# A change to a kernel

A Trainium2 kernel in raw Bass. Each change is traced through the code before it is run; then its result is given, and at the end why.

## The inputs

From the reference program:

~~~python
D_MODEL = 1024
BATCH = 1
SEQ = 128
DEPTH = 2
DEC_BATCH = 1
DEC_SEQ = 128
PAST_LEN = 128
GRID_W = 64
N_MIXERS = 2
EPS = 1e-6
D_RNN = 1280
LRU_BLOCKS = 16
LRU_BLOCK = D_RNN // LRU_BLOCKS
CONV_W = 4
CONV_LEFT = 2
LRU_C = 8.0
N_HEADS = 8
HEAD_DIM = 64
V_DIM = 2 * HEAD_DIM
QK_W = N_HEADS * 2 * HEAD_DIM
ROPE_PAIRS = HEAD_DIM // 4
ROPE_THETA = 10000.0
Q_BLOCK = 128
N_EXPERTS = 64
N_GROUPS = 8
TOPK_GROUPS = 4
TOP_K = 8
D_EXPERT = 256
D_SHARED = 256
ROUTED_SCALE = 2.5
kernel_name = 'hybrid_rglru_diffattn_moe_diffusion_step'
_drawn_inputs = setup_inputs
def setup_inputs(seed: int = 0) -> dict:
    key = jax.random.key(seed)
    ks = jax.random.split(key, 32)
    n_lru = (DEPTH + N_MIXERS - 1) // N_MIXERS
    n_attn = DEPTH // N_MIXERS
    D = D_MODEL
    def nrm(k, shape, scale):
        return jax.random.normal(k, shape, jnp.float32) * scale
    u = jax.random.uniform(ks[15], (n_lru, 2, D_RNN), jnp.float32, 0.9, 0.999)
    return {
        'x_prompt': nrm(ks[0], (BATCH, SEQ, D), 1.0),
        'x_sample': nrm(ks[1], (DEC_BATCH, DEC_SEQ, D), 1.0),
        'c': nrm(ks[2], (DEC_BATCH, D), 1.0),
        'state_lru': nrm(ks[3], (DEC_BATCH, n_lru, 2, D_RNN), 0.5),
        'cache_k': nrm(ks[4], (DEC_BATCH, n_attn, PAST_LEN, N_HEADS, 2 * HEAD_DIM), 1.0),
        'cache_v': nrm(ks[5], (DEC_BATCH, n_attn, PAST_LEN, N_HEADS, V_DIM), 1.0),
        'c_ctx': nrm(ks[6], (D,), 1.0),
        'mod_w': nrm(ks[7], (DEPTH, D, 6 * D), 0.5 * D ** -0.5),
        'mod_b': nrm(ks[8], (DEPTH, 6 * D), 0.02),
        'norm_g': 1.0 + nrm(ks[9], (DEPTH, 4, D), 0.05),
        'lru_w_in': nrm(ks[10], (n_lru, D, 2 * D_RNN), D ** -0.5),
        'lru_conv_w': nrm(ks[11], (n_lru, CONV_W, D_RNN), CONV_W ** -0.5),
        'lru_conv_b': nrm(ks[12], (n_lru, D_RNN), 0.02),
        'lru_gate_w': nrm(ks[13], (n_lru, 2, 2, LRU_BLOCKS, LRU_BLOCK, LRU_BLOCK), LRU_BLOCK ** -0.5),
        'lru_gate_b': nrm(ks[14], (n_lru, 2, 2, D_RNN), 0.1),
        'lru_lambda': jnp.log(u) - jnp.log1p(-u),
        'lru_w_out': nrm(ks[16], (n_lru, D_RNN, D), D_RNN ** -0.5),
        'attn_w_qkv': nrm(ks[17], (n_attn, D, 3 * QK_W), D ** -0.5),
        'attn_lambda': nrm(ks[18], (n_attn, 4, HEAD_DIM), 0.1),
        'attn_subln': 1.0 + nrm(ks[19], (n_attn, V_DIM), 0.05),
        'attn_w_o': nrm(ks[20], (n_attn, N_HEADS * V_DIM, D), (N_HEADS * V_DIM) ** -0.5),
        'moe_router': nrm(ks[21], (DEPTH, D, N_EXPERTS), D ** -0.5),
        'moe_router_bias': nrm(ks[22], (DEPTH, N_EXPERTS), 0.01),
        'moe_w_gate': nrm(ks[23], (DEPTH, N_EXPERTS, D, D_EXPERT), D ** -0.5),
        'moe_w_up': nrm(ks[24], (DEPTH, N_EXPERTS, D, D_EXPERT), D ** -0.5),
        'moe_w_down': nrm(ks[25], (DEPTH, N_EXPERTS, D_EXPERT, D), D_EXPERT ** -0.5),
        'shared_w_gate': nrm(ks[26], (DEPTH, D, D_SHARED), D ** -0.5),
        'shared_w_up': nrm(ks[27], (DEPTH, D, D_SHARED), D ** -0.5),
        'shared_w_down': nrm(ks[28], (DEPTH, D_SHARED, D), D_SHARED ** -0.5),
    }
def setup_inputs(seed=0):
    import zlib
    import numpy as np
    out = dict(_drawn_inputs(seed))
    spreads = {}
    factors = {}
    for name, (base, spread) in spreads.items():
        noise = np.random.default_rng([zlib.crc32(name.encode()), seed]).standard_normal(out[name].shape)
        drawn = base * np.exp(spread * noise) if base else spread * noise
        out[name] = __import__('jax').numpy.asarray(drawn.astype(out[name].dtype))
    for name, factor in factors.items():
        out[name] = (out[name] * factor).astype(out[name].dtype)
    return out
~~~

## The kernel

This version passes the check below. Parts that the changes do not touch are left out, as marked.

~~~python
import itertools
import math
from collections import namedtuple
from contextlib import ExitStack
import numpy as np
import concourse.bass as bass
from concourse import mybir
F32 = mybir.dt.float32
I32 = mybir.dt.int32
U32 = mybir.dt.uint32
BF16 = mybir.dt.bfloat16
ALU = mybir.AluOpType
ACT = mybir.ActivationFunctionType
AX = mybir.AxisListType.X
P = 128
NS = 2
T = NS * P
D = 1024
KD = D // P
R = 1280
KR = R // P
BLK = 80
HALF = 640
H = 8
HD = 64
# ... lines 26 to 29 left out
SLOTS = 64
XITEMS = T * 8 // SLOTS
RING = 4
GATE_SLOTS, DOWN_SLOTS = RING + 2, RING + 1
GATE_LOADS = (E - RING) // GATE_SLOTS + 1
DOWN_LOADS = (E - RING) // DOWN_SLOTS + 1
STATIC = GATE_SLOTS
BODY = "ABABABDB"
ROUNDS = 3
PASSES = 2 + ROUNDS * len(BODY)
COLS = 4 * PASSES
ITEMS = COLS + 2 * XITEMS
# ... lines 42 to 45 left out
MIDDLE = PASSES - len(BODY)
# ... lines 47 to 55 left out
    for _ in range(ROUNDS):
# ... lines 57 to 70 left out
MB = 512
# ... lines 72 to 91 left out
C_ID, C_TRI, C_ONE, C_IOTA, C_E, C_EPS, C_COS, C_SIN = 0, 128, 256, 384, 448, 449, 450, 514
# ... lines 93 to 128 left out
vecs_turned vecs_ready cond_ready mod_summed mod_act mod_dve mod_done early_ready dve_step act_step
rms_in xn_ready xT_turned hT_dve hT_act end_gate_loaded gains_ready rows_turned rows_copied gains_stored gains_loaded
# ... lines 131 to 137 stand in the diff
sc_done nm_ready p_ready w_ready wt_turned wt_ready pv_done o_copied o_squared o_rms o_normed oT_turned
oT_act oT_dve caches_stored outputs_stored
""".split()
PAIR_SEMAPHORES = """
s_ready gathered xg_act xg_dve gu_done silu_ready h_ready h_turned hT_ready down_done
# ... lines 143 to 152 left out
        self.eng, self.sem, self.n = eng, sem, 0
    def keep(self, ins):
        ins.then_inc(self.sem, 1)
        self.n += 1
    def settle(self):
        self.eng.wait_ge(self.sem, self.n)
# ... lines 159 to 165 left out
def trunk(nc, a, outs, gains):
    y_prompt, y_sample, new_state, new_k, new_v = outs
    ctx = ExitStack()
    with ctx:
# ... lines 170 to 173 left out
        extra = [namedtuple("Extra", ["loaded"] + PAIR_SEMAPHORES)(
            *[sem[f"x{L}_{n}"] for n in ["loaded"] + PAIR_SEMAPHORES]) for L in (0, 1)]
# ... lines 176 to 181 left out
        junk = sb("junk", [P, D])
        rows = sb("rows", [P, 4, P])
# ... lines 184 to 194 left out
        PS = ctx.enter_context(nc.psum_tensor("PS", [P, 8, 512], F32))
        ident, tri, ones = con[:, C_ID:C_ID + P], con[:, C_TRI:C_TRI + P], con[:, C_ONE:C_ONE + P]
# ... lines 197 to 224 left out
        Qs = [[Q[:, k, :] for k in range(KR)],
              [ggb_flat[:, k * T:(k + 1) * T] for k in range(KD)]
              + [junk[:, k * T:(k + 1) * T] for k in range(KR - KD)]]
        sides = [ring[:, 2 - half, 5120:5120 + 3 * T].rearrange("p (c t) -> p c t", c=3) for half in range(2)]
        mrow_late, mrow_last = (ring[:, q, 4096:6144].rearrange("p (b n) -> p b n", b=4) for q in (0, 3))
        both16 = sb("both16", [P, P])
        sp = both16[:, 0:12 * KR].rearrange("p (i n) -> p i n", i=6)
# ... lines 232 to 246 stand in the diff
        gtop = c(NS, NG, 8)
        gsc, gm8, idxf, gmask = c(NS, NG), c(NS, 8), c(NS, 8), c(NS, NG)
# ... lines 249 to 259 left out
        diag_flat = diag[:, :, :].rearrange("p i n -> p (i n)")
# ... lines 261 to 270 stand in the diff
        c = Carve()
        qkv = c(3, NS, D)
        kv_c = c(2, D)
# ... lines 274 to 296 left out
        GAIN_ROWS = [(0, 32, rows[0:32, 0, :]), (32, 16, lam_flat[0:16, 0:P]), (48, 16, lam_flat[0:16, P:2 * P])]
# ... lines 298 to 314 left out
        for half in range(2):
            cols, hs = slice(half * 512, (half + 1) * 512), slice(half * 4, half * 4 + 4)
# ... lines 317 to 320 left out
        def unit(u):
            half, rest = divmod(u, 4)
# ... lines 323 to 344 left out
        PARTS = {16: ("part2_loaded", 0, [place4[:, 0:2048], place4[:, 2048:4096]]),
                 22: ("part2_loaded", 32, [ring[:, q, 2048:4096] for q in (2, 3)])}
        for at, first_, ms in ((0, 0, (17, 19, 21)), (2, 1, (18, 20, 23))):
# ... lines 348 to 356 left out
        def bc(ap, axis, n):
            v = ap.unsqueeze(axis)
            shape = list(v.shape)
            shape[axis] = n
            return v.to_broadcast(shape)
# ... lines 362 to 403 left out
        def extra_items(eng, count, body):
            with eng.If(count > 0):
                body(0)
                with eng.If(count > 1):
                    with eng.Fori(1, XITEMS) as i:
                        with eng.If(i < count):
# ... lines 410 to 418 stand in the diff
        @block.sync
        def _(eng):
            def load_rows(n, src, k, width):
# ... lines 422 to 431 left out
                for rows_, cols in pieces:
                    eng.dma_start(v[:, rows_, cols], src[:, rows_, cols]).then_inc(done, 16)
# ... lines 434 to 439 left out
            def load_shared_in(w, src, done):
                eng.dma_start(w, src.rearrange("(k p) f -> p k f", p=P)).then_inc(done, 16)
# ... lines 442 to 448 left out
            def refill(L, p):
# ... lines 450 to 475 left out
                eng.wait_ge(s.down_done, 2 * done)
# ... lines 477 to 481 left out
            def extra_loads(L):
                xs = extra[L]
                eng.wait_ge(s.sh_summed, 4 * L + 4)
                count = eng.value_load(xtab[0:1, X_COUNT:X_COUNT + 1], min_val=0, max_val=XITEMS)
                def load_item(i):
                    if not isinstance(i, int):
                        eng.wait_ge(xs.down_done, i * 2)
# ... lines 489 to 493 left out
            def moe_loads(L, first):
# ... lines 495 to 522 left out
                eng.wait_ge(s.xtable_ready, 2 * L + 1)
                for p in range(REFILLS):
                    if p == SHARED_GATE + 1:
                        eng.wait_ge(s.sh_summed, 4 * L + 1)
                        load_shared_in(sh_in_w, a["shared_w_up"][L], s.shared_up_loaded)
                    if p == SHARED_UP + 1:
                        eng.wait_ge(s.sh_summed, 4 * L + 2)
# ... lines 530 to 539 left out
            def load_win(part):
                k = 4 * "AB".index(part)
                src = a["lru_w_in"][0].rearrange("(k p) n -> p k n", p=P)[:, k:k + 4, R:2 * R]
                eng.dma_start(ring_view(f"win{part}", 4, R)[:, :, 0:HALF], src[:, :, 0:HALF])\
                   .then_inc(s.part0_loaded if part == "A" else s.part1_loaded, 16)
# ... lines 545 to 548 left out
            def load_parts(m):
                name, _, views = PARTS[m]
                src = a["mod_w"][1].rearrange("(k p) n -> p k n", p=P)[:, :, (m - 12) * MB:(m - 11) * MB]
# ... lines 552 to 557 left out
            def load_gates(d):
                eng.wait_ge(s.gate_zeroed, d + 1)
                src = a["lru_gate_w"][0, d].rearrange("g (h b) i j -> b i (g h) j", h=2)
                for b in range(8):
                    lo, end = b * BLK, (b + 1) * BLK
# ... lines 563 to 569 left out
            def load_first(m, half):
                src = a["mod_w"][0].rearrange("(k p) n -> p k n", p=P)
                v = ring_view(f"mod{m}", KD, MB)
                cols = slice(256 * half, 256 * half + 256)
# ... lines 574 to 577 left out
            def load_first_win(pieces):
                src = a["lru_w_in"][0].rearrange("(k p) n -> p k n", p=P)[:, 0:4, R:2 * R]
# ... lines 580 to 679 left out
        def _(eng):
# ... lines 681 to 690 left out
            def store_gains(i):
                at, n, src = GAIN_ROWS[i]
# ... lines 693 to 707 left out
        def _(eng):
            def mm(out, lhsT, rhs, first, last):
                return eng.matmul(out, lhsT, rhs, start=first, stop=last, skip_group_check=True)
# ... lines 711 to 721 left out
            def turn_gains(i):
                at, n, _ = GAIN_ROWS[i]
# ... lines 724 to 761 left out
            def win(part, c, k0=0, k1=4):
# ... lines 763 to 767 left out
                for k in range(k0, k1):
                    first, last = part == "A" and k == 0 and c % 2 == 0, part == "B" and k == 3
# ... lines 770 to 803 left out
            def sum_first(m, half):
# ... lines 805 to 811 left out
                cols = slice(256 * half, 256 * half + 256)
# ... lines 813 to 939 left out
            def gather(sg_, j, Sb, ready=None):
                eng.wait_ge(sg_.s_ready, j + 1 if ready is None else ready)
# ... lines 942 to 952 stand in the diff
                eng.wait_ge(sg_.xg_dve, j + 1)
                wait_loaded()
                for k in range(KD):
                    for lo, n, q in places:
# ... lines 957 to 977 left out
            def down(sg_, j, places, wait_loaded):
                eng.wait_ge(sg_.hT_ready, j + 1)
                wait_loaded()
                for half in range(2):
                    for fc in range(2):
                        for lo, n, q in places:
                            at = fc * D + half * 512
                            ins = mm(PS[lo:lo + n, 4 + half, :], hT2[:, fc, lo:lo + n],
                                     down_place(q)[:, at:at + 512], fc == 0, fc == 1)
                    ins.then_inc(sg_.down_done, 1)
            def turn_slots(sg_, item, j, buf):
# ... lines 989 to 1012 stand in the diff
                    def wait_loaded():
# ... lines 1014 to 1024 left out
                def pass_down(p):
# ... lines 1026 to 1029 left out
                    down(s, L * PASSES + p, lanes(p, DOWN_SLOTS), wait_loaded)
# ... lines 1031 to 1042 left out
                router(L, 1).then_inc(s.router_summed, 1)
                def turn_plain(b):
# ... lines 1045 to 1049 left out
                    ins.then_inc(s.xm_turned, 1)
                def shared_in(w, bank, fc, first=0, end=KD):
                    for k in range(first, end):
# ... lines 1053 to 1061 stand in the diff
                for st in range(NS):
                    ins = mm(PS[:, 5, st * E:(st + 1) * E], logitsT[:, st * P:(st + 1) * P],
                             con[:, C_FOLD:C_FOLD + E], True, True)
                ins.then_inc(s.logits_done, 1)
                if not L:
# ... lines 1067 to 1085 stand in the diff
                eng.wait_ge(s.pos_ready, L + 1)
                turn_slots(s, 0, L * PASSES, 0)
                def list_experts():
                    eng.wait_ge(s.plan_dve, PLAN_DVE["cols_ready"] + 4 * L)
                    mm(PS[0:1, 3, 128:128 + COLS], ecol[0:E, :], M[0:E, :], True, True).then_inc(s.plan_pe, 1)
                eng.wait_ge(s.xg_act, L * PASSES + 1)
                eng.wait_ge(s.xg_dve, L * PASSES + 1)
# ... lines 1093 to 1098 left out
                def plan_spread():
# ... lines 1100 to 1104 left out
                    eng.wait_ge(s.xtable_ready, 2 * L + 1)
# ... lines 1106 to 1124 left out
                def shared_down(st):
                    eng.wait_ge(s.shared_down_loaded, 16 * (L + 1))
                    eng.wait_ge(s.sh_h, L + 1)
# ... lines 1128 to 1131 left out
                    ins.then_inc(s.sh_summed, 1)
                def shared_into_hidden(loaded_):
                    eng.wait_ge(loaded_, 16 * (L + 1))
                    shared_in(sh_in_w, 4, 0)
                    shared_in(sh_in_w, 4, 1).then_inc(s.sh_summed, 1)
                def one_pass(p):
                    j, i, item, more = L * PASSES + p, p % 2, 4 * p, p < PASSES - 1
                    first, opens, drained = p == 0, p == 1, p == MIDDLE - 1
# ... lines 1140 to 1152 left out
                    elif not first:
                        pass_gate_up(p)
                        if opens:
                            eng.wait_ge(s.s_ready, L * PASSES + 3)
# ... lines 1157 to 1170 left out
                    if more and not drained:
# ... lines 1172 to 1175 left out
                    if p == EXTRAS:
                        eng.wait_ge(s.xtable_ready, 2 * L + 2)
                    if p == SHARED_GATE:
                        eng.wait_ge(s.sh_silu, L + 1)
                    if p == SHARED_UP:
                        eng.wait_ge(s.sh_h, L + 1)
                    pass_down(p)
                    if drained:
                        for st in range(NS):
                            scatter(s, j, st, i)
                    elif more:
                        turn_slots(s, item + 4, j + 1, 1 - i)
                xs = extra[L]
                def extra_item(i):
# ... lines 1190 to 1198 stand in the diff
                    for k in range(KD):
                        for m, w in enumerate((x_gate_w, x_up_w)):
# ... lines 1201 to 1206 left out
                    for fc in range(2):
                        for half in range(2):
                            at = fc * D + half * 512
                            ins = mm(PS[64 * half:64 * half + 64, 4 + half, :], hT2[:, fc, 64 * half:64 * half + 64],
                                     x_down_w[:, at:at + 512], fc == 0, fc == 1)
# ... lines 1212 to 1224 stand in the diff
                        j = L * PASSES + p
                        count = eng.value_load(xtab[0:1, X_COUNT:X_COUNT + 1], min_val=0, max_val=XITEMS)
                        extra_items(eng, count, extra_item)
# ... lines 1228 to 1234 stand in the diff
                norm_turn(2, b)
            def project(pos, st, first, end):
# ... lines 1237 to 1263 left out
            def score(u):
# ... lines 1265 to 1276 left out
                for hh in range(2):
                    h = h0 + hh
                    for comp in range(2):
                        lo = comp * HD
# ... lines 1281 to 1336 left out
            def wo_last():
                loaded(eng, N_WO + 3)
                w = ring_view(N_WO + 3, 2, D)
                for half in range(2):
                    for st in range(NS):
# ... lines 1342 to 1344 left out
                        ins.then_inc(s.y_done, 1)
# ... lines 1346 to 1420 left out
        def _(eng):
# ... lines 1422 to 1480 left out
            def norm_out(n):
                act.settle()
                for i, bank in enumerate(Y_BANKS):
                    st = bank // 2
                    eng.wait_ge(s.y_done, 4 * (n - 1) + i + 1)
# ... lines 1486 to 1495 left out
            def copy_mods(group):
                eng.wait_ge(s.mod_summed, mod_at(MOD_GROUPS[group][-1]) + 1)
                eng.copy(MOD_ROWS[group], PS[:, MOD_BANKS[group], :]).then_inc(s.mod_act, 1)
# ... lines 1499 to 1567 left out
            def copy_hidden(sg_, j):
                eng.wait_ge(sg_.h_turned, j + 1)
                eng.copy(hT2.rearrange("p f n -> p (f n)"), PS[:, 7, 0:F]).then_inc(sg_.hT_ready, 1)
            def copy_gathered(sg_, j):
# ... lines 1572 to 1585 stand in the diff
                    norm_in(n)
                    copy_mods(7)
                eng.wait_ge(s.router_summed, L + 1)
                if L:
                    eng.wait_ge(s.caches_stored, 48)
                eng.copy(logitsT, PS[:, 4, 0:T]).then_inc(s.router_copied, 1)
                eng.wait_ge(s.logits_done, L + 1)
                eng.activation(scores, PS[:, 5, 0:NS * E].rearrange("p (s e) -> p s e", s=NS), ACT.Sigmoid)\
# ... lines 1594 to 1604 stand in the diff
                def shared_silu():
                    eng.wait_ge(s.sh_summed, 4 * L + 1)
                    eng.activation(shg.rearrange("p c t -> p (c t)"), PS[:, 4, :], ACT.Silu).then_inc(s.sh_silu, 1)
                def copy_plan():
                    eng.wait_ge(s.ppT_turned, L + 1)
                    act.keep(eng.copy(ppT[0:E, :], PS[0:E, 4, 0:T]))
                    eng.copy(combT[0:E, :], PS[0:E, 4, T:2 * T]).then_inc(s.ppT_ready, 1)
                def group(it, last, first=False, drained=False):
                    for i in range(2):
# ... lines 1614 to 1618 left out
                        if isinstance(it, int) and it * 2 + i == SHARED_GATE:
# ... lines 1620 to 1629 stand in the diff
                with eng.Fori(SHARED_GATE // 2 + 1, MIDDLE // 2 - 1) as it:
                    group(it, False)
                group(MIDDLE // 2 - 1, False, drained=True)
                xs = extra[L]
                eng.wait_ge(s.xtable_ready, 2 * L + 2)
                count = eng.value_load(xtab[0:1, X_COUNT:X_COUNT + 1], min_val=0, max_val=XITEMS)
                def extra_item(i):
                    copy_gathered(xs, i)
                    eng.wait_ge(xs.gu_done, i + 1)
                    eng.activation(hE[0:64, :].rearrange("p (c q) -> p q c", c=2),
# ... lines 1640 to 1646 stand in the diff
                    group(it, it == PASSES // 2 - 1)
# ... lines 1648 to 1656 left out
            def copy_turned(g):
                eng.wait_ge(s.qk_turned, g + 1)
                eng.copy(TURNS[g][1], PS[:, 2 + g % 2, :].rearrange("p (h t) -> p h t", h=4)).then_inc(s.qkT_act, 1)
# ... lines 1660 to 1673 left out
            def copy_weights(u):
# ... lines 1675 to 1678 left out
                eng.copy(wmT[:, u % 2, 0:n], PS[:, 6, 0:n]).then_inc(s.wt_ready, 1)
# ... lines 1680 to 1744 left out
        def _(eng):
# ... lines 1746 to 1766 left out
            def copy_gains(i):
                _, n, dst = GAIN_ROWS[i]
# ... lines 1769 to 1810 left out
            def adaln_vectors(first, end):
                lo, hi = 4 * first, 4 * end
# ... lines 1813 to 1823 left out
            def first_quarter(half):
# ... lines 1825 to 1828 left out
                cols = slice(256 * half, 256 * half + 256)
                eng.tensor_copy(MOD_ROWS[0][:, cols], PS[:, FIRST_SUMS[half], cols]).then_inc(s.mod_dve, 1)
# ... lines 1831 to 1834 left out
                lo = 2 * half
# ... lines 1836 to 1906 left out
            def squares(d, first, end):
                for c in range(first, end):
# ... lines 1909 to 1911 left out
                    eng.scalar_tensor_tensor(out=Qs[d][c], in0=sq[:, c % 2, :], scalar=1.0, in1=Qs[d][c],
                                             op0=ALU.add, op1=ALU.mult).then_inc(s.q_ready, 1)
# ... lines 1914 to 1929 left out
            gated_inputs(0)
# ... lines 1931 to 1938 stand in the diff
                scan(1, c)
                dve.settle()
                dve.keep(eng.tensor_tensor(Qs[0][c], IUs[0][:, c, :], IUs[1][:, c, :], ALU.add))
# ... lines 1942 to 1946 left out
            def gate_gain(n):
                L, q = divmod(n, 2)
                eng.tensor_tensor(gg[:, n].rearrange("p s k -> p k s"), modT[:, L, 24 * q + 16:24 * q + 24],
                                  bc(gvec(L, 2 * q + 1), 2, NS), ALU.mult).then_inc(s.gains_ready, 1)
# ... lines 1951 to 1974 left out
            def one_hots(sg_, item, j, buf):
                eng.tensor_tensor(S[buf].rearrange("p s (e n) -> p s e n", e=4),
                                  bc(bc(iota[:, 0:32], 1, 4), 1, NS),
                                  bc(posL[:, bass.ds(item, 4), :].rearrange("p e s -> p s e"), 3, 32),
                                  ALU.is_equal).then_inc(sg_.s_ready, 1)
            def copy_slots(sg_, j, turned_):
# ... lines 1981 to 1988 stand in the diff
                eng.scalar_tensor_tensor(out=hE.rearrange("p (c q) -> p c q", c=2),
# ... lines 1990 to 2018 stand in the diff
                dve.settle()
# ... lines 2020 to 2063 left out
            def moe(L):
# ... lines 2065 to 2078 left out
                def shared_hidden():
                    eng.wait_ge(s.sh_silu, L + 1)
                    eng.wait_ge(s.sh_summed, 4 * L + 2)
                    eng.tensor_tensor(shh.rearrange("p c t -> p (c t)"), shg.rearrange("p c t -> p (c t)"), PS[:, 4, :],
                                      ALU.mult).then_inc(s.sh_h, 1)
# ... lines 2084 to 2090 stand in the diff
                                           ALU.mult))
                dve.settle()
                dve.keep(eng.tensor_scalar(places(0, 2 * STATIC, 0), pp[:, :, 0:STATIC], -1.0, None, ALU.add))
                dve.keep(eng.tensor_scalar(places(0, 2 * STATIC, 1), pp[:, :, 0:STATIC], -33.0, None, ALU.add))
                dve.settle()
                one_hots(s, 0, L * PASSES, 0)
                dve.keep(eng.scalar_tensor_tensor(out=nb[0:E, 0, 8:9], in0=PS[0:E, 5, 0:1], scalar=float(E),
                                                  in1=con[0:E, C_KEY:C_KEY + 1], op0=ALU.mult, op1=ALU.add))
# ... lines 2099 to 2107 stand in the diff
                    gate_gain(n)
                copy_gathered(s, L * PASSES)
# ... lines 2110 to 2126 left out
                eng.tensor_reduce(nb[0:E, 0, 4:5], nb[0:E, 0, 0:4], AX, ALU.add).then_inc(s.plan_dve, 1)
                copy_slots(s, L * PASSES, wT[0])
                eng.wait_ge(s.plan_pe, PLAN_PE["ids_done"] + PLAN_STEPS * L)
                eng.tensor_copy(xtab[0:1, 0:COLS], PS[0:1, 3, 128:128 + COLS]).then_inc(s.xtable_ready, 1)
# ... lines 2131 to 2147 left out
                eng.scalar_tensor_tensor(out=bM[0:E, :], in0=bM[0:E, :], scalar=nb[0:E, 0, 11:12], in1=Mx[0:E, :],
                                         op0=ALU.add, op1=ALU.mult).then_inc(s.plan_dve, 1)
                if L:
                    copy_gains(2)
                def spread_table():
                    table = PS[:, 2, 0:4 * COLS].rearrange("p (s w e) -> p w s e", s=NS, w=2)
                    eng.wait_ge(s.plan_pe, PLAN_PE["table_done"] + PLAN_STEPS * L)
# ... lines 2155 to 2162 stand in the diff
                    dve.keep(eng.tensor_copy(xtab[0:1, X_IDS:X_IDS + XITEMS], PS[0:1, 5, 256:288]))
                    table = PS[:, 5, 288:416].rearrange("p (s w x) -> p w s x", s=NS, w=2)
                    for sub in range(2):
# ... lines 2166 to 2174 stand in the diff
                        item = it * 8 + 4 * i
                        if not (first and i == 0):
                            if not (last and i == 1):
                                one_hots(s, item + 4, j + 1, (i + 1) % 2)
# ... lines 2179 to 2182 left out
                            shared_hidden()
                        if not ((last or drained) and i == 1):
# ... lines 2185 to 2199 stand in the diff
                with eng.Fori(SHARED_UP // 2 + 1, MIDDLE // 2 - 1) as it:
                    group(it, False)
                group(MIDDLE // 2 - 1, False, drained=True)
                xs = extra[L]
                eng.wait_ge(s.xtable_ready, 2 * L + 2)
                count = eng.value_load(xtab[0:1, X_COUNT:X_COUNT + 1], min_val=0, max_val=XITEMS)
                def extra_item(i):
                    for m in range(2):
                        eng.tensor_tensor(S[1][:, :, 64 * m:64 * m + 64].rearrange("p s (e n) -> p s e n", e=2),
                                          bc(bc(iota[:, 0:32], 1, 2), 1, NS),
                                          bc(posL[:, bass.ds(i * 2 + COLS, 2), :].rearrange("p e s -> p s e"), 3, 32),
# ... lines 2211 to 2221 stand in the diff
                                      PS[64:128, 6, 0:F].rearrange("p (q c) -> p q c", c=2), wslot[64:128, 0:1], None,
                                      ALU.mult).then_inc(xs.h_ready, 1)
# ... lines 2224 to 2226 left out
                    eng.wait_ge(xs.hT_ready, i * 3 + 1)
                    for m in range(2):
# ... lines 2229 to 2235 stand in the diff
                copy_gathered(s, L * PASSES + MIDDLE)
                copy_slots(s, L * PASSES + MIDDLE, wT[0])
                for it in range(MIDDLE // 2, PASSES // 2):
                    group(it, it == PASSES // 2 - 1)
                residual(n)
            moe(0)
            def rope_in_place(w, half):
                cols = slice(half * 512, (half + 1) * 512)
                src = qkv[:, w, 1, cols].rearrange("p (h a b j) -> p h a b j", h=H, a=2, b=2)
# ... lines 2245 to 2250 left out
                src = qkv[:, w, 1, cols].rearrange("p (h d) -> p h d", h=H)
                dve.keep(eng.tensor_tensor(src, src, bc(con[:, C_COS:C_COS + HD], 1, H), ALU.mult))
                dve.settle()
                eng.tensor_tensor(qkv[:, w, 1, cols], qkv[:, w, 1, cols], rope, ALU.add).then_inc(s.roped, 1)
# ... lines 2255 to 2394 left out
~~~

## The check

Each version is built for the chip and then run in the instruction-level simulator with its race detector on. The run must end, and the outputs must be finite and agree with the reference within bounds. A version can fail by a data race, a semaphore race, a deadlock, NaN or inf, wrong values, a read of memory that it has not written, or a refusal by the build. The simulator fills memory that was never written with NaN and refuses most reads of bytes that still belong to an earlier tile.

## Change 1, to the kernel above

~~~diff
--- before.py
+++ after.py
@@ -131,7 +131,7 @@
 win_done gelu_ready xr_ready xc_ready gate_summed gates_ready tanh_exp_done q_ready m_ready
 ix_ready u_ready exps_done decay_ready yT_ready wout_half mixer_done
 state_ready router_loaded halves_loaded rms_out x_new
-logits_done scores_ready xm_turned xm_act xm_rest sh_summed sh_silu sh_h router_summed router_copied
+logits_done scores_ready xm_turned xm_act sh_summed sh_silu sh_h router_summed router_copied
 mask_ready ranks_done pos_ready plan_dve plan_pe ppT_turned ppT_ready
 xtable_ready
 y_done qkv_summed qkv_act qkv_dve roped qk_turned qkT_act qkT_dve
@@ -232,15 +232,13 @@
         hl = sb("hl", [P, 2, KR])
         hlT = rows[0:2 * KR, 1, :]
         c = Carve()
-        parts = [junk[:, :].bitcast(BF16), c(D).bitcast(BF16), c(D).bitcast(BF16)]
+        xm = [c(D) for _ in range(NS)]
         xg, hE, hT2 = c(KD, P), c(F), c(2, P)
-        wT32 = c(NS * P)
-        c(D // 2 - NS * P)
-        S = [c(P).bitcast(BF16).rearrange("p (s n) -> p s n", s=NS) for _ in range(2)]
-        wT = [c(P).bitcast(BF16) for _ in range(2)]
+        S = [c(NS, P) for _ in range(2)]
+        wT = [c(NS * P) for _ in range(2)]
         wslot = c(8)
-        posL, com3 = c(ITEMS, NS), c(3 * ITEMS * NS // 2).bitcast(BF16).rearrange("p (s e q) -> p s e q", s=NS, q=3)
-        com_rest = c(NS, COLS)
+        posL, com = c(ITEMS, NS), c(NS, ITEMS)
+        c(ITEMS * NS // 2 + NS * COLS)
         x_down_w = W[:, c.at:c.at + F * D // P]
         shg, shh = c(2, T), c(2, T)
         scores, sel, masked, rep, mask, comb, pp = (c(NS, E) for _ in range(7))
@@ -261,10 +259,7 @@
         sh_in_w = ggb[:, :, :].rearrange("p s n -> p (s n)").rearrange("p (k f) -> p k f", k=KD)
         x_gate_w, x_up_w = (v.rearrange("p a n -> p (a n)") for v in (ggb[:, :, :], hT[:, :, :]))
         sh_down_w = hT[:, :, :].rearrange("p k t -> p (k t)").rearrange("p (c n) -> p c n", c=2)
-        orest = diag_flat[:, 0:D]
-        oparts = [diag_flat[:, D:D + D // 2].bitcast(BF16), diag_flat[:, D + D // 2:2 * D].bitcast(BF16),
-                  rows[:, :, :].rearrange("p i n -> p (i n)").bitcast(BF16)]
-        ident16, minus16 = both16[:, 0:P // 2].bitcast(BF16), both16[:, P // 2:P].bitcast(BF16)
+        out_rows = diag_flat[:, 0:D]
         idx = sb("idx", [P, NS, 8], U32)
         xtab = xtab_place.bitcast(I32)
         X_IDS, X_COUNT = COLS, COLS + XITEMS
@@ -410,9 +405,9 @@
                             body(i)
         def gain_rows(n):
             return gains[16 * n:16 * n + 16, :].rearrange("(s k) p -> s (k p)", s=NS).partition_broadcast(P)
-        def part_rows(part, b):
+        def xm_rows(b):
             st, half = divmod(b, 2)
-            return parts[part][:, st * D:(st + 1) * D].rearrange("p (k q) -> p k q", k=KD)[:, :, half * 64:(half + 1) * 64]
+            return xm[st].rearrange("p (k q) -> p k q", k=KD)[:, :, half * 64:(half + 1) * 64]
         def bank_rows(b):
             return PS[:, XM_BANKS[b], :].rearrange("p (q k) -> p k q", k=KD)
         block = ctx.enter_context(nc.Block())
@@ -942,11 +937,9 @@
                 for half in range(2):
                     for i in range(4):
                         k = half * 4 + i
-                        for part in range(3):
-                            for st in range(NS):
-                                ins = mm(PS[:, 6 + half, i * P:(i + 1) * P],
-                                         parts[part][:, st * D + k * P:st * D + (k + 1) * P], Sb[:, st, :],
-                                         part + st == 0, part + st == 3)
+                        for st in range(NS):
+                            ins = mm(PS[:, 6 + half, i * P:(i + 1) * P],
+                                     xm[st][:, k * P:(k + 1) * P], Sb[:, st, :], st == 0, st == NS - 1)
                     ins.then_inc(sg_.gathered, 1)
             def gate_up(sg_, j, places, wait_loaded, within=None):
                 eng.wait_ge(sg_.xg_act, j + 1)
@@ -989,24 +982,22 @@
                 eng.wait_ge(sg_.s_ready, j + 1)
                 eng.wait_ge(sg_.xg_dve, j + 1)
                 for st in range(NS):
-                    mm(PS[:, 7, 256 + st * P:256 + (st + 1) * P], S[buf][:, st, :], ident16, st == 0, True)
-                    ins = mm(PS[:, 7, 0:12], S[buf][:, st, :],
-                             com3[:, st, bass.ds(item, 4), :].rearrange("p e q -> p (e q)"), False, st == 1)
+                    mm(PS[:, 7, 256 + st * P:256 + (st + 1) * P], S[buf][:, st, :], ident, st == 0, True)
+                    ins = mm(PS[:, 7, 0:4], S[buf][:, st, :], com[:, st, bass.ds(item, 4)], False, st == 1)
                 ins.then_inc(sg_.wT_turned, 1)
             def scatter(sg_, j, st, buf, first=False):
                 eng.wait_ge(sg_.wT_ready, 5 * j + 1)
-                for part in range(3):
-                    eng.wait_ge((sg_.o_act, sg_.o_act, sg_.o_dve)[part], 3 * j + (2, 3, 3)[part])
-                    for half in range(2):
-                        mm(PS[:, 2 * st + half, :], wT[buf][:, st * P:(st + 1) * P],
-                           oparts[part][:, half * 512:(half + 1) * 512], first and part == 0, False)
-            def scatter_whole(sg_, j):
+                for half in range(2):
+                    eng.wait_ge((sg_.o_act, sg_.o_dve)[half], j + 1)
+                    mm(PS[:, 2 * st + half, :], wT[buf][:, st * P:(st + 1) * P],
+                       out_rows[:, half * 512:(half + 1) * 512], first, False)
+            def scatter_whole(sg_, j, buf):
                 eng.wait_ge(sg_.wT_ready, 5 * j + 1)
                 for half in range(2):
-                    eng.wait_ge((sg_.o_act, sg_.o_dve)[half], 3 * j + 3)
+                    eng.wait_ge((sg_.o_act, sg_.o_dve)[half], j + 1)
                     for st in range(NS):
-                        mm(PS[:, 2 * st + half, :], wT32[:, st * P:(st + 1) * P],
-                           orest[:, half * 512:(half + 1) * 512], False, False).then_inc(s.y_done, 1)
+                        mm(PS[:, 2 * st + half, :], wT[buf][:, st * P:(st + 1) * P],
+                           out_rows[:, half * 512:(half + 1) * 512], False, False).then_inc(s.y_done, 1)
             def moe(L):
                 def pass_gate_up(p):
                     j = L * PASSES + p
@@ -1053,9 +1044,6 @@
                         ins = mm(PS[:, bank, fc * T:(fc + 1) * T], w[:, k, fc * P:(fc + 1) * P], hT[:, k, :],
                                  k == 0, k == KD - 1)
                     return ins
-                def rest_in_bank(part, b):
-                    eng.wait_ge(s.xm_act, 12 * L + 4 * part + b + 1)
-                    mm(bank_rows(b), minus16, part_rows(part, b), False, False).then_inc(s.xm_rest, 1)
                 if L:
                     turn_plain(0)
                 eng.wait_ge(s.router_copied, L + 1)
@@ -1067,19 +1055,16 @@
                     eng.wait_ge(s.early_ready, 5)
                 for b in range(L, 4):
                     turn_plain(b)
-                for b in range(4):
-                    rest_in_bank(0, b)
                 if L:
+                    eng.wait_ge(s.scores_ready, L + 1)
                     turn_mods(7)
-                for b in range(4):
-                    rest_in_bank(1, b)
                 eng.wait_ge(s.mask_ready, L + 1)
                 mm(PS[:, 4, 0:E], tri, mask[:, 0, :], True, True)
                 mm(PS[:, 4, E:2 * E], ones, mask[:, 0, :], True, False)
                 mm(PS[:, 4, E:2 * E], tri, mask[:, 1, :], False, True)
                 mm(PS[0:E, 5, 0:1], mask[:, 0, :], ones[:, 0:1], True, False)
                 mm(PS[0:E, 5, 0:1], mask[:, 1, :], ones[:, 0:1], False, True).then_inc(s.ranks_done, 1)
-                eng.wait_ge(s.xm_act, 12 * (L + 1))
+                eng.wait_ge(s.xm_act, 4 * (L + 1))
                 gather(s, L * PASSES, S[0])
                 eng.wait_ge(s.plan_dve, PLAN_DVE["keys_ready"] + 4 * L)
                 mm(PS[0:E, 3, 64:128], ones[0:E, 0:E], key[0:E, :], True, True).then_inc(s.plan_pe, 1)
@@ -1190,9 +1175,8 @@
                     gather(xs, i, S[1], i * 2 + 2)
                     eng.wait_ge(xs.xg_dve, i + 1)
                     for st in range(NS):
-                        mm(PS[:, 7, 256 + st * P:256 + (st + 1) * P], S[1][:, st, :], ident16, st == 0, True)
-                        ins = mm(PS[:, 7, 0:6], S[1][:, st, :],
-                                 com3[:, st, bass.ds(i * 2 + COLS, 2), :].rearrange("p e q -> p (e q)"), False, st == 1)
+                        mm(PS[:, 7, 256 + st * P:256 + (st + 1) * P], S[1][:, st, :], ident, st == 0, True)
+                        ins = mm(PS[:, 7, 0:2], S[1][:, st, :], com[:, st, bass.ds(i * 2 + COLS, 2)], False, st == 1)
                     ins.then_inc(xs.wT_turned, 1)
                     eng.wait_ge(xs.xg_act, i + 1)
                     eng.wait_ge(xs.loaded, i * 48 + 48)
@@ -1212,13 +1196,13 @@
                             if fc:
                                 ins.then_inc(xs.down_done, 1)
                     eng.wait_ge(xs.wT_ready, i * 5 + 1)
-                    eng.wait_ge(xs.o_act, i * 3 + 3)
-                    eng.wait_ge(xs.o_dve, i * 3 + 3)
+                    eng.wait_ge(xs.o_act, i + 1)
+                    eng.wait_ge(xs.o_dve, i + 1)
                     for st in range(NS):
                         for half in range(2):
                             lo = 64 * half
-                            ins = mm(PS[:, 2 * st + half, :], wT32[lo:lo + 64, st * P:(st + 1) * P],
-                                     orest[lo:lo + 64, half * 512:(half + 1) * 512], False, False)
+                            ins = mm(PS[:, 2 * st + half, :], wT[1][lo:lo + 64, st * P:(st + 1) * P],
+                                     out_rows[lo:lo + 64, half * 512:(half + 1) * 512], False, False)
                         ins.then_inc(xs.scattered, 1)
                 for p in range(PASSES):
                     if p == MIDDLE:
@@ -1228,7 +1212,7 @@
                         gather(s, j, S[0])
                         turn_slots(s, 4 * p, j, 0)
                     one_pass(p)
-                scatter_whole(s, (L + 1) * PASSES - 1)
+                scatter_whole(s, (L + 1) * PASSES - 1, 1)
             moe(0)
             sum_mod(16)
             for b in range(4):
@@ -1572,14 +1556,8 @@
                 eng.wait_ge(sg_.gathered, 2 * j + 1)
                 eng.copy(xg[:, 0:4, :].rearrange("p k n -> p (k n)"), PS[:, 6, :]).then_inc(sg_.xg_act, 1)
             def copy_down(sg_, j):
-                for half in range(2):
-                    eng.wait_ge(sg_.down_done, 2 * j + half + 1)
-                    eng.copy(oparts[0][:, half * 512:(half + 1) * 512], PS[:, 4 + half, :]).then_inc(sg_.o_act, 1)
-                eng.wait_ge(sg_.o_dve, 3 * j + 2)
-                eng.copy(oparts[1], orest).then_inc(sg_.o_act, 1)
-            def copy_half_down(sg_, j):
                 eng.wait_ge(sg_.down_done, 2 * j + 1)
-                eng.copy(orest[:, 0:512], PS[:, 4, :]).then_inc(sg_.o_act, 3)
+                eng.copy(out_rows[:, 0:512], PS[:, 4, :]).then_inc(sg_.o_act, 1)
             def moe(L):
                 n = 2 * L + 1
                 if L:
@@ -1594,11 +1572,7 @@
                    .then_inc(s.scores_ready, 1)
                 for b in range(4):
                     eng.wait_ge(s.xm_turned, 4 * L + b + 1)
-                    eng.copy(part_rows(0, b), bank_rows(b)).then_inc(s.xm_act, 1)
-                for part in (1, 2):
-                    for b in range(4):
-                        eng.wait_ge(s.xm_rest, 8 * L + 4 * (part - 1) + b + 1)
-                        eng.copy(part_rows(part, b), bank_rows(b)).then_inc(s.xm_act, 1)
+                    eng.copy(xm_rows(b), bank_rows(b)).then_inc(s.xm_act, 1)
                 act.settle()
                 act.keep(eng.activation(stat[:, 0, 0:1], epsc, ACT.Silu))
                 copy_gathered(s, L * PASSES)
@@ -1620,10 +1594,7 @@
                             shared_silu()
                         if not ((last or drained) and i == 1):
                             copy_gathered(s, j + 1)
-                        if last and i == 1:
-                            copy_half_down(s, j)
-                        else:
-                            copy_down(s, j)
+                        copy_down(s, j)
                 group(0, False, True)
                 for it in range(1, SHARED_GATE // 2 + 1):
                     group(it, False)
@@ -1640,7 +1611,7 @@
                                    PS[0:64, 6, 0:F].rearrange("p (q c) -> p q c", c=2), ACT.Silu)\
                        .then_inc(xs.silu_ready, 1)
                     eng.wait_ge(xs.down_done, i * 2 + 1)
-                    eng.copy(orest[0:64, 0:512], PS[0:64, 4, :]).then_inc(xs.o_act, 3)
+                    eng.copy(out_rows[0:64, 0:512], PS[0:64, 4, :]).then_inc(xs.o_act, 1)
                 extra_items(eng, count, extra_item)
                 copy_gathered(s, L * PASSES + MIDDLE)
                 for it in range(MIDDLE // 2, PASSES // 2):
@@ -1931,8 +1902,6 @@
             squares(0, 0, KR)
             gated_inputs(1)
             squares(1, 0, KR)
-            dve.keep(eng.tensor_copy(ident16, ident))
-            dve.keep(eng.tensor_scalar(minus16, ident, -1.0, None, ALU.mult))
             for c in range(KR):
                 scan(0, c)
             for c in range(KR):
@@ -1981,8 +1950,8 @@
                 eng.wait_ge(sg_.wT_turned, j + 1)
                 eng.tensor_copy(turned_, PS[:, 7, 256:512]).then_inc(sg_.wT_ready, 1)
                 for e in range(4):
-                    eng.tensor_reduce(wslot[e * 32:(e + 1) * 32, 0:1], PS[e * 32:(e + 1) * 32, 7, 3 * e:3 * e + 3],
-                                      AX, ALU.add).then_inc(sg_.wT_ready, 1)
+                    eng.tensor_copy(wslot[e * 32:(e + 1) * 32, 0:1], PS[e * 32:(e + 1) * 32, 7, e:e + 1])\
+                       .then_inc(sg_.wT_ready, 1)
             def hidden(sg_, j):
                 eng.wait_ge(sg_.silu_ready, j + 1)
                 eng.wait_ge(sg_.wT_ready, 5 * j + 5)
@@ -1990,29 +1959,12 @@
                                          in0=sg.rearrange("p (q c) -> p c q", c=2), scalar=wslot[:, 0:1],
                                          in1=PS[:, 6, F:2 * F].rearrange("p (q c) -> p c q", c=2),
                                          op0=ALU.mult, op1=ALU.mult).then_inc(sg_.h_ready, 1)
-            def weight_parts(c3, src, rest):
-                dve.keep(eng.tensor_copy(c3(0), src))
-                dve.settle()
-                dve.keep(eng.tensor_tensor(rest, src, c3(0), ALU.subtract))
-                dve.settle()
-                dve.keep(eng.tensor_copy(c3(1), rest))
-                dve.settle()
-                return eng.tensor_tensor(c3(2), rest, c3(1), ALU.subtract)
             def copy_gathered(sg_, j):
                 eng.wait_ge(sg_.gathered, 2 * j + 2)
                 eng.tensor_copy(xg[:, 4:8, :].rearrange("p k n -> p (k n)"), PS[:, 7, :]).then_inc(sg_.xg_dve, 1)
-            def rest_of_down(sg_, j):
-                for half in range(2):
-                    cols = slice(half * 512, (half + 1) * 512)
-                    eng.wait_ge(sg_.o_act, 3 * j + half + 1)
-                    eng.tensor_tensor(orest[:, cols], PS[:, 4 + half, :], oparts[0][:, cols], ALU.subtract)\
-                       .then_inc(sg_.o_dve, 1)
-            def lowest_of_down(sg_, j):
-                eng.wait_ge(sg_.o_act, 3 * j + 3)
-                eng.tensor_tensor(oparts[2], orest, oparts[1], ALU.subtract).then_inc(sg_.o_dve, 1)
-            def copy_half_down(sg_, j):
+            def copy_down(sg_, j):
                 eng.wait_ge(sg_.down_done, 2 * j + 2)
-                eng.tensor_copy(orest[:, 512:1024], PS[:, 5, :]).then_inc(sg_.o_dve, 3)
+                eng.tensor_copy(out_rows[:, 512:1024], PS[:, 5, :]).then_inc(sg_.o_dve, 1)
             def route(L):
                 eng.wait_ge(s.scores_ready, L + 1)
                 dve.keep(eng.tensor_tensor(sel, scores, bc(bias[:, L, :], 1, NS), ALU.add))
@@ -2084,7 +2036,7 @@
                 def places(first, end, sub):
                     return posL[:, first + sub:end:2, :].rearrange("p e s -> p s e")
                 def paired(first, end):
-                    return lambda q: com3[:, :, first:end, q].rearrange("p s (e two) -> p s e two", two=2)
+                    return com[:, :, first:end].rearrange("p s (e two) -> p s e two", two=2)
                 eng.wait_ge(s.ranks_done, L + 1)
                 dve.settle()
                 dve.keep(eng.tensor_tensor(pp, PS[:, 4, 0:NS * E].rearrange("p (s e) -> p s e", s=NS), mask,
@@ -2099,9 +2051,7 @@
                 dve.settle()
                 eng.tensor_scalar(key[0:E, :], ident[0:E, 0:E], nb[0:E, 0, 8:9], None, ALU.mult)\
                    .then_inc(s.plan_dve, 1)
-                weight_parts(paired(0, 2 * STATIC), bc(comb[:, :, 0:STATIC], 3, 2),
-                             com_rest[:, :, 0:2 * STATIC].rearrange("p s (e two) -> p s e two", two=2))\
-                    .then_inc(s.pos_ready, 1)
+                eng.tensor_copy(paired(0, 2 * STATIC), bc(comb[:, :, 0:STATIC], 3, 2)).then_inc(s.pos_ready, 1)
                 if L:
                     eng.wait_ge(s.mod_done, 9)
                     adaln_vectors(22, MODS)
@@ -2155,8 +2105,7 @@
                     dve.keep(eng.tensor_tensor(posL[:, 2 * STATIC:COLS, :].rearrange("p e s -> p s e"),
                                                table[:, 0, :, 2 * STATIC:],
                                                bc(con[:, C_PLACE + 2 * STATIC:C_PLACE + COLS], 1, NS), ALU.add))
-                    dve.keep(weight_parts(lambda q: com3[:, :, 2 * STATIC:COLS, q], table[:, 1, :, 2 * STATIC:],
-                                          com_rest[:, :, 2 * STATIC:COLS]))
+                    dve.keep(eng.tensor_copy(com[:, :, 2 * STATIC:COLS], table[:, 1, :, 2 * STATIC:]))
                     dve.settle()
                 def extra_table():
                     eng.wait_ge(s.plan_pe, PLAN_PE["extra_done"] + PLAN_STEPS * L)
@@ -2166,9 +2115,7 @@
                         dve.keep(eng.tensor_scalar(places(COLS, ITEMS, sub), table[:, 0], -1.0 - 32 * sub, None,
                                                    ALU.add))
                     dve.settle()
-                    weight_parts(paired(COLS, ITEMS), bc(table[:, 1], 3, 2),
-                                 com_rest[:, :, 0:2 * XITEMS].rearrange("p s (e two) -> p s e two", two=2))\
-                        .then_inc(s.xtable_ready, 1)
+                    eng.tensor_copy(paired(COLS, ITEMS), bc(table[:, 1], 3, 2)).then_inc(s.xtable_ready, 1)
                 def group(it, last, first=False, drained=False):
                     for i in range(2):
                         j = L * PASSES + it * 2 + i
@@ -2185,15 +2132,9 @@
                             copy_gathered(s, j + 1)
                         if first and i == 0:
                             spread_table()
-                        if last and i == 1:
-                            copy_half_down(s, j)
-                        elif drained and i == 1:
-                            rest_of_down(s, j)
-                            lowest_of_down(s, j)
-                        else:
-                            rest_of_down(s, j)
-                            copy_slots(s, j + 1, wT32 if last else wT[(i + 1) % 2])
-                            lowest_of_down(s, j)
+                        copy_down(s, j)
+                        if not ((last or drained) and i == 1):
+                            copy_slots(s, j + 1, wT[(i + 1) % 2])
                 group(0, False, True)
                 for it in range(1, SHARED_UP // 2 + 1):
                     group(it, False)
@@ -2211,11 +2152,11 @@
                                           ALU.is_equal).then_inc(xs.s_ready, 1)
                     copy_gathered(xs, i)
                     eng.wait_ge(xs.wT_turned, i + 1)
-                    eng.tensor_copy(wT32, PS[:, 7, 256:512]).then_inc(xs.wT_ready, 1)
+                    eng.tensor_copy(wT[1], PS[:, 7, 256:512]).then_inc(xs.wT_ready, 1)
                     for e in range(4):
-                        at = 3 * (e % 2)
-                        eng.tensor_reduce(wslot[e * 32:(e + 1) * 32, 0:1], PS[e * 32:(e + 1) * 32, 7, at:at + 3],
-                                          AX, ALU.add).then_inc(xs.wT_ready, 1)
+                        at = e % 2
+                        eng.tensor_copy(wslot[e * 32:(e + 1) * 32, 0:1], PS[e * 32:(e + 1) * 32, 7, at:at + 1])\
+                           .then_inc(xs.wT_ready, 1)
                     eng.wait_ge(xs.gu_done, i + 1)
                     eng.wait_ge(xs.wT_ready, i * 5 + 5)
                     eng.tensor_scalar(hE[64:128, :].rearrange("p (c q) -> p q c", c=2),
@@ -2229,7 +2170,7 @@
                         eng.tensor_tensor(hT2[:, :, 64 * m:64 * m + 64], turned_[:, :, 0, :], sg[:, 0:P].rearrange("p (f n) -> p f n", f=2), ALU.mult)\
                            .then_inc(xs.hT_ready, 1)
                     eng.wait_ge(xs.down_done, i * 2 + 2)
-                    eng.tensor_copy(orest[64:128, 512:1024], PS[64:128, 5, :]).then_inc(xs.o_dve, 3)
+                    eng.tensor_copy(out_rows[64:128, 512:1024], PS[64:128, 5, :]).then_inc(xs.o_dve, 1)
                     eng.wait_ge(xs.scattered, i * 2 + 2)
                     eng.tensor_copy(lam[:, 7:8], epsc)
                 extra_items(eng, count, extra_item)
~~~

### Trace

1. The diff, hunk by hunk.
- Semaphore `xm_rest` is removed.
- Layout: `parts` (bf16; junk and W) becomes `xm`, two f32 rows in W. `S`, `wT` and `com` become f32, and `wT32`, `com3` and `com_rest` go.
- `orest` and `oparts` become `out_rows = diag_flat[:, 0:D]`; `ident16` and `minus16` go.
- `part_rows` becomes `xm_rows`.
- `gather`: banks 6 and 7, two matmuls per block instead of six.
- `turn_slots`, `scatter`, `scatter_whole`: f32 operands, and waits on `o_act`/`o_dve` at j+1.
- PE moe: `rest_in_bank` is removed, `scores_ready` is awaited before `turn_mods(7)`, and `xm_act` is awaited at 4(L+1).
- PE extras: 2 weight columns, `wT[1]`, `out_rows`, counts i+1.
- ACT: one `copy_down` of bank 4; four `xm` copies.
- DVE: the bf16 identities, `weight_parts` and the remainder steps go; `copy_down` reads bank 5; `wslot` is copied instead of reduced.

2. Space. Before, two `c(D)`; now also two. Before, `wT32` 256 + filler 256 + `S` 2x128 + `wT` 2x128 = 1024 words; now `S` 2x256 + `wT` 2x256 = 1024. Before, `com3` 1.5·ITEMS·NS + `com_rest` NS·COLS; now `com` ITEMS·NS + filler 0.5·ITEMS·NS + NS·COLS. The totals match, so `x_down_w`, `shg`, `scores` and the rest keep their addresses.

3. Do `xm` and the enlarged `S` overwrite W data still in use? In layer 1 W held `qkv = c(3, NS, D)`: q is words 0:2048, which is where `xm` lies, and k is 2048:4096. With F = 256 (`PS[:, 7, 0:F]` fills 2x128), `S[0]` starts at 2048+1024+256+256 = 3584, inside k. ACT waits `caches_stored` 48 before the logits copy and so before both `scores_ready` and the xm copies. DVE `route` waits `scores_ready` before it reaches `one_hots`. Both writers therefore follow the cache stores. In layer 0, `router_summed` precedes both. The mixer's own W carving is left out, but old `parts[1]` also occupied W[0:1024] and was written with only ACT/PE handshakes in addition.

4. `xm` is now written while later `turn_plain` calls may still run; old `parts[1]` waited for all four. Can their source be overwritten? The source lines are left out. If the source is `hT`, `shared_in` still reads `hT[:, k, :]` well after `xm` is filled, so hT lives outside it. The output form (tokens by 8 x 64 features per half) fits a transpose of hT. No printed line shows an overlap; this is a small residual risk.

5. Removing `rest_in_bank` removes PE waits on ACT. Which waits went with it? It made PE follow the sigmoid, which reads bank 5, because ACT issues the xm copies after the sigmoid. For L = 1, `turn_mods(7)` now waits `scores_ready` at 2 explicitly. Could `turn_mods(7)` hit an XM bank that ACT is still copying? In the old order it ran between `rest_in_bank(0, b)` and `rest_in_bank(1, b)`, while all 512 columns of each XM bank still held live partial sums; it could not have written one. The rank matmuls in 4 and 5 follow `mask_ready`, which DVE gives after `scores_ready`, and bank 4's logits copy is covered by `router_copied`. `gather` into 6 and 7 and the key matmul into 3 follow `xm_act` 4(L+1). ACT gives four increments per layer: 4, then 8. This closes.

6. Gather arithmetic. Start is `st == 0`, stop is `st == NS - 1`, and the two matmuls of one block are adjacent. A later block's start clears the bank's bits, as the Trainium skill's PSUM page says, but not data of finished blocks. Both operands are f32: `xm` [128,128] stationary, `Sb[:, st, :]` 128 columns.

7. `turn_slots`. `PS[:,7,256:384]` with start clears bank 7. Columns 384:512 at st=1 and 0:4 at st=0 then find clear bits and overwrite; 0:4 at st=1 adds. `copy_slots` copies column e for partitions 32e.., which is the weight of item+e; old columns 3e..3e+2 summed the parts of that same weight. Extras: 2 columns, `e % 2`, matching old `3 * (e % 2)`. The four wslot copies plus the wT copy give five increments, so `5 * j + 5` still holds.

8. Who writes `com` before its first read? Columns 0:12 come from `paired(0, 2*STATIC)`, which increments `pos_ready`; PE waits `pos_ready` L+1 before `turn_slots(s, 0, ...)`. Columns 12:COLS come in `spread_table` in pass 0, followed by `dve.settle()`. Their first reader is pass 3's `turn_slots`, which waits `s_ready` from a `one_hots` that DVE issues later. Passes 1 and 2 read 4:12, disjoint. Columns COLS:ITEMS come from the copy that increments `xtable_ready`, and the preceding settle covers posL and xtab. `paired` now returns an AP, and both printed callers pass it as an AP. The shapes are [P, NS, n, 2] on both sides.

9. Does dropping the settles in `weight_parts` expose a DVE read-after-write? The skill warns that the engine's drain gives no such safety. The new copy reads `comb`, which `route` makes before the settles printed ahead of it, and writes `com`, which DVE does not read back. In `spread_table` the posL add and the com copy touch different bytes, and one settle follows both.

10. `out_rows` counts. ACT copies bank 4 after `down_done` 2j+1 and DVE copies bank 5 after 2j+2; each increments once per pass. PE waits j+1 on the matching half. First: j=0 waits 1. Middle: j=17 waits 18. Last of layer 0: j=25 (PASSES = 26) waits 26. Layer 1 ends at 52. Extras use i+1 on their own semaphores. Each semaphore has one incrementing engine.

11. Can pass j+1 overwrite `out_rows` while scatter j reads it? The new copies follow `down_done` of j+1. The normal scatter call sits in lines left out; for the drained pass the printed call precedes the extras. Old `oparts[0]` needed the same position, as ACT wrote it straight after `down_done`. Matmuls complete in program order, so that increment means scatter j finished. Banks 4 and 5 are likewise reused only after scatter awaited both copies.

12. `wT[1]` replaces `wT32` in extras and in the last pass. MIDDLE = 18, so the drained pass is j=17 and its scatter reads `wT[1]`. The first extra writes `wT[1]` after `xs.wT_turned`, a PE matmul issued after that scatter. Item i+1 likewise follows item i's scatter. Pass 18 uses `wT[0]`; pass 19 rewrites `wT[1]` after its own `wT_turned`. At it=12, i=0, `copy_slots` fills `wT[(0+1)%2]` for j=25, and `scatter_whole(..., 1)` reads it.

13. Deadlock? DVE now runs `copy_down(j)` then `copy_slots(j+1)`; PE runs `pass_down(p)` then `turn_slots` j+1, and `turn_slots` needs only `s_ready` and `xg_dve`, both given earlier in the DVE body. ACT's `copy_gathered(j+1)` comes before `copy_down(j)`, as before. The ACT/DVE remainder handshake is gone. No cycle appears.

14. Legality and accuracy. f32 matmuls with up to 512 moving columns stay within one bank, and no operand pair mixes f32 with bf16. Copies start at partitions 0, 32, 64 or 96. Removing the bf16 splits drops no term: sums of three parts are replaced by the full value.

15. Forecast. No fault is found. The riskiest new access is the early write of `xm` and `S` over W; in layer 1 `eng.wait_ge(s.caches_stored, 48)` with `scores_ready` puts both writers after the cache stores. The residual risk lies in left-out lines (the mixer carving, the `turn_plain` source). The version should pass.

Verdict before the run: it passes the check (chance of passing: 89 in 100).

### Result

The version passed the check. It also gave the right result on a Trainium2 chip.

## Why change 1 passed

A near version failed with a data race:

~~~text
PsumBankConflict: PSUM bank conflict (core 0): Activation READ(PS) and the earlier PE WRITE(PS) both use PSUM bank 5, partitions 0-31, and nothing orders them: the earlier instruction is PE instruction #2831 and engine Activation is only synchronized with PE instructions through #2815.
Prior Instruction I-8099 :  PE Matmult out=[dt.float32@PS_set+2742:[[4096, 128], [8, 2], [1, 2]]] in=[dt.float32@con_set+578:[[871, 128], [1, 4]], dt.float32@W_set+14720:[[19536, 128], [1, 128]]] start_tensor_calc=True stop_tensor_calc=True tile_size=(128, 128) tile_position=(0, 0)  update:S[mod_done]++1
[cut]
~~~

From that version to this one:

~~~diff
--- before.py
+++ after.py
@@ -1057,4 +1057,5 @@
                     turn_plain(b)
                 if L:
+                    eng.wait_ge(s.scores_ready, L + 1)
                     turn_mods(7)
                 eng.wait_ge(s.mask_ready, L + 1)
~~~

The fragile place is PSUM bank 5 early in `moe` of layer 1. ACT reads the logits there with `eng.activation(scores, PS[:, 5, 0:NS * E]...`, and PE runs `turn_mods(7)` soon after the logits matmuls; the message calls the PE write the earlier of the two. The message puts PE #2831's output at `PS_set+2742`. Bank 5 starts at 5 x 512 = 2560, so the output starts at column 182, clear of the logits in columns 0 to 127. Disjoint columns do not help: the Trainium skill's PSUM page says two engines collide on one bank and quadrant whatever the addresses.

In the kernel before the change, `rest_in_bank(0, b)` stood ahead of `turn_mods(7)` and waited on `xm_act`. ACT issues those copies after the sigmoid on a strict FIFO queue, so that wait also put PE behind the sigmoid. The change deletes `rest_in_bank` and its wait with it.

The near version has no replacement. Its message reports an Activation read of bank 5 that nothing orders with PE #2831, whose update is `mod_done`. The matmul is therefore one of `turn_mods`. The ACT instruction is cut off, but PE already waits for `router_copied`, and the only ACT compute instruction between that increment and `scores_ready` is the sigmoid; so the added wait newly orders the sigmoid alone, and the sigmoid is the read. The passing version adds only `eng.wait_ge(s.scores_ready, L + 1)`, value 2 in layer 1, met when the sigmoid increments `scores_ready`.

The trace in hindsight. The forecast was right. Step 5 decided it: it asked which waits left with `rest_in_bank`, saw that they had kept PE behind the sigmoid on bank 5, and named the `scores_ready` wait at 2 before `turn_mods(7)`.

The recount agrees: 1024 words on both sides, `S[0]` at 3584, PASSES 26, MIDDLE 18, `com` columns 0:12 first, final counts 26 and 52.

Steps 3 and 4 rested partly on left-out lines (the mixer's W carving, the source of `turn_plain`), as did step 9 for `comb` and step 11 for the ordinary scatter call. The simulator pass and the right chip result leave no sign of a fault in these places.

To carry over. When a change deletes a block of matmuls together with its semaphore wait, list every later PE write that the wait also held back, and check for each PSUM bank it touches that another engine's earlier read is still ordered before it, even at disjoint columns.
